# A change to a kernel

A Trainium2 kernel in raw Bass. Each change is traced through the code before it is run; then its result is given, and at the end why.

## The inputs

From the reference program:

~~~python
D_MODEL = 1024
BATCH = 1
SEQ = 1024
DEPTH = 2
N_MIXERS = 2
N_ATTN_LAYERS = (DEPTH + 1) // 2
N_POOL_LAYERS = DEPTH // 2
N_HEADS = 8
HEAD_DIM = D_MODEL // (2 * N_HEADS)
V_DIM = 2 * HEAD_DIM
QK_WIDTH = 2 * N_HEADS * HEAD_DIM
ROT_DIM = HEAD_DIM // 4
ROPE_THETA = 500000.0
Q_BLOCK = 128
SUBLN_EPS = 1e-5
POOL_WINDOWS = (2, 4, 8, 16)
N_POOL_GROUPS = len(POOL_WINDOWS)
POOL_GROUP_DIM = D_MODEL // N_POOL_GROUPS
N_GROUPS = 4
EXPERTS_PER_GROUP = 8
N_EXPERTS = N_GROUPS * EXPERTS_PER_GROUP
TOP_K = 2
D_EXPERT = D_MODEL // 2
MOE_BLOCK = 128
ROUTER_BIAS_SCALE = 0.01
DEEPNORM_ALPHA = (2 * DEPTH) ** 0.25
DEEPNORM_BETA = (8 * DEPTH) ** -0.25
LN_EPS = 1e-5
CHUNK = 64
EPS = 1e-6
ROPE_THETA_2 = 10000.0
RET_HEADS = 4
RET_HEAD_DIM = 64
RET_WIDTH = RET_HEADS * RET_HEAD_DIM
MLA_HEADS = 8
MLA_NOPE = 64
MLA_ROPE = 32
MLA_V = 64
MLA_WIDTH = MLA_HEADS * MLA_V
MLA_Q_RANK = 256
MLA_KV_RANK = 128
GLA_HEADS = 4
GLA_DK = 32
GLA_DV = 64
GLA_KWIDTH = GLA_HEADS * GLA_DK
def setup_inputs(seed=0):
    out = dict(first_inputs(seed))
    for name, value in second_inputs(seed + 1).items():
        if name != "x":
            out[name + "_2"] = value
    return out
def setup_inputs(seed=0):
    import zlib
    import numpy as np
    out = dict(_drawn_inputs(seed))
    spreads = {}
    factors = {'attn_lk1': 3.566,
     'attn_lq2': 4.2,
     'attn_sub_g': 4.379,
     'pool_scale': 6.112,
     'moe_b_grp_router': 6.973,
     'moe_b_exp_router': 5.045,
     'norm_w_2': 6.9,
     'ada_b_2': 2.87,
     'mla_q_norm_2': 8.0,
     'w_uq_2': 2.723,
     'mla_kv_norm_2': 8.0,
     'gla_b_g2_2': 8.0,
     'gla_norm_2': 8.0,
     'final_norm_2': 2.874}
    for name, (base, spread) in spreads.items():
        noise = np.random.default_rng([zlib.crc32(name.encode()), seed]).standard_normal(out[name].shape)
        drawn = base * np.exp(spread * noise) if base else spread * noise
        out[name] = jnp.asarray(drawn.astype(out[name].dtype))
    for name, factor in factors.items():
        out[name] = (out[name] * factor).astype(out[name].dtype)
    return out
~~~

## The kernel

This version passes the check below. Parts that the changes do not touch are left out, as marked.

~~~python
import math
from contextlib import ExitStack
import numpy as np
import concourse.bass as bass
from concourse import mybir
F32 = mybir.dt.float32
F32R = mybir.dt.float32r
I32 = mybir.dt.int32
F16 = mybir.dt.float16
ALU = mybir.AluOpType
ACT = mybir.ActivationFunctionType
AX = mybir.AxisListType
# ... lines 13 to 16 left out
KC = D // P
HALF = 512
HEADS = 8
HD = 64
VD = 2 * HD
QKV = 3 * D
ROT = HD // 4
LAMBDA_INIT = 0.8 - 0.6 * math.exp(0.0)
ALPHA = 4 ** 0.25
LN_EPS = 1e-5
RMS_EPS = 1e-6
NEG = -1.0e30
NOWHERE = 65536.0
GROUPS, PER_GROUP = 4, 8
EXPERTS = GROUPS * PER_GROUP
DE = D // 2
OVER = 2 * SEQ // P
BLOCKS = EXPERTS + OVER
BCOLS = BLOCKS + 2
POOL_WINDOWS = (2, 4, 8, 16)
PG = D // len(POOL_WINDOWS)
RH, RD = 4, 64
MH, NOPE, ROPE_D, MV = 8, 64, 32, 64
MQ = NOPE + ROPE_D
MQR, MKVR = 256, 128
GH, GDK, GDV, GRANK = 4, 32, 64, 16
CH = 64
COLS = {}
_at = 0
for _n, _w in (("rq", 256), ("rk", 256), ("rv", 256), ("rz", 256), ("mq", 256), ("mkv", 128), ("mkr", 32),
               ("mz", 512), ("gq", 128), ("gk", 128), ("gv", 256), ("gg", 16), ("gz", 256)):
    COLS[_n] = (_at, _at + _w)
    _at += _w
IN_COLS = _at
NCHUNK = 6
CW = IN_COLS // NCHUNK
def constant_parts():
    p = np.arange(P)[:, None]
    c = np.arange(P)[None, :]
    f = np.float32
    parts = {
        "ident": (p == c).astype(f),
        "causal": np.where(c > p, f(NEG), f(0)),
        "chunked": np.where((c >= CH) & (p < CH), f(NEG), f(0)),
        "before": (p < c).astype(f),
        "iota": np.broadcast_to(np.arange(P, dtype=f), (P, P)),
        "token": (p + P * np.arange(TILES)[None, :]).astype(f),
    }
    inv = f(500000.0) ** (-np.arange(0, ROT, 2, dtype=f) / f(ROT))
    ang = np.arange(SEQ, dtype=f)[:, None] * inv[None, :].astype(f)
    for name, t in (("rcos", np.cos(ang)), ("rsin", np.sin(ang))):
        parts[name] = t.astype(f).reshape(TILES, P, ROT // 2).transpose(1, 0, 2).reshape(P, -1)
    parts["inv"] = np.broadcast_to(f(10000.0) ** (-np.arange(RD // 2, dtype=f) / f(RD // 2)), (P, RD // 2))
    lg = np.log1p(-np.exp2(-5.0 - np.arange(RH, dtype=f))).astype(np.float64)
    j, i = np.arange(P)[:, None, None] % CH, np.arange(CH)[None, None, :]
    scale = RD ** -0.5
    parts["decay"] = (np.exp(lg[None, :, None] * np.abs(i - j)) * scale).reshape(P, -1)
    head = 2 * np.arange(2)[None, :, None] + (np.arange(P) // RD)[:, None, None]
    parts["rqw"] = np.exp(lg[head] * (np.arange(P)[None, None, :] % CH + 1.0)).reshape(P, -1)
    parts["rkw"] = np.exp(lg[None, :] * (CH - 1.0 - np.arange(P)[:, None] % CH)) * scale
    parts["ra"] = np.exp(CH * lg[head[:, :, 0]])
    parts["ghead"] = (p // GDK == np.arange(GH)[None, :]).astype(f)
    parts["scan"] = np.broadcast_to((np.arange(P) % CH != 0).astype(f), (P, P))
    parts["past"] = (np.arange(CH)[None, :] >= p % CH).astype(f)
    return {n: np.ascontiguousarray(a, dtype=f) for n, a in parts.items()}
def inverse_counts():
    t = np.arange(SEQ)
    return np.stack([1.0 / np.minimum(t + 1, w) for w in POOL_WINDOWS]).astype(np.float32).reshape(1, -1)
LINE, STEP, ROW = 64, 32, 2048
FIRST = 16512
FILLED = [0]
def lined(nc, stack, name, shape, dt=F32, wide=False):
    def take(label, size, *form):
        FILLED[0] += size
        t = stack.enter_context(nc.sbuf_tensor(label, *form))
        stack.callback(lambda: FILLED.__setitem__(0, FILLED[0] - size))
        return t
    size = -(-4 * math.prod(shape[1:]) // STEP) * STEP
    line = ROW if dt == F32R and size >= ROW and wide else LINE
    gap = -(FILLED[0] + FIRST) % line
    if size >= 256 and gap:
        take(f"{name}_gap", gap, [P, gap // 4], F32)
    return take(name, size, shape, dt)
class Phase:
    def __init__(self, nc, name):
        self.nc, self.name = nc, name
    def __enter__(self):
        self.stack = ExitStack()
        self.sems = []
        return self
    def sb(self, name, shape, dt=F32):
        return lined(self.nc, self.stack, f"{self.name}_{name}", shape, dt, self.name[:3] in ("qkv", "exp"))
    def ps(self, name, shape):
        return self.stack.enter_context(self.nc.psum_tensor(f"{self.name}_{name}", shape, F32))
    def sem(self, name):
        s = self.nc.alloc_semaphore(f"{self.name}_{name}")
        self.sems.append(s)
        return s
    def __exit__(self, *exc):
# ... lines 116 to 122 stand in the diff
    def __call__(self, ins):
        self.n += 1
        ins.then_inc(self.sem, 1)
        return ins
    def wait(self):
        self.eng.wait_ge(self.sem, self.base + self.n)
def rows(ap, i):
    return ap[i * P:(i + 1) * P, :] if isinstance(i, int) else ap[bass.ds(i * P, P), :]
SETTLED = []
def settle(eng):
    eng.sem_inc(SETTLED[-1], 1)
class Angles:
    def __init__(self, ph, K, positions, tabs):
        self.K, self.positions, self.tabs = K, positions, tabs
        n = RD // 2
        self.pi, self.pf = ph.sb("pos_i", [P, TILES], I32), ph.sb("pos_f", [P, TILES])
        self.ang, self.kf = ph.sb("ang", [P, TILES, n]), ph.sb("kf", [P, TILES, n])
        self.r, self.t = ph.sb("rest", [P, 2, TILES, n]), ph.sb("tabs", [P, 2, TILES, n])
        self.ki = ph.sb("ki", [P, TILES, n], I32)
        self.p_in, self.own, self.r_ready, self.t_ready, self.t_stored = (
            ph.sem(n) for n in ("p_in", "ang_own", "rest_ready", "tabs_ready", "tabs_stored"))
    def load(self, nc, sp):
        with nc.allow_non_contiguous_dma(reason="1024 positions"):
            sp.dma_start(self.pi[:, :], self.positions.rearrange("o (t p) -> p (o t)", p=P)).then_inc(self.p_in, 16)
    def reduce(self, dve):
        two_pi = 2 * math.pi
        c1 = 6.28125
        c2 = float(np.float32(np.round((two_pi - c1) * 2 ** 22) / 2 ** 22))
        c3 = two_pi - c1 - c2
        ch = Chain(dve, self.own)
        pf, ang, kf, ki = self.pf, self.ang, self.kf, self.ki
        shape = [P, TILES, RD // 2]
        def step(ins):
            ch(ins)
            ch.wait()
        dve.wait_ge(self.p_in, 16)
        step(dve.tensor_copy(pf[:, :], self.pi[:, :]))
        step(dve.tensor_tensor(ang[:, :, :], pf[:, :].unsqueeze(2).to_broadcast(shape),
                               self.K["inv"].unsqueeze(1).to_broadcast(shape), ALU.mult))
        for n, turn in enumerate((0.25, 0.0)):
            r = self.r[:, n, :, :]
            step(dve.tensor_scalar(kf[:, :, :], ang[:, :, :], 1.0 / two_pi, turn, ALU.mult, ALU.add))
            step(dve.tensor_copy(ki[:, :, :], kf[:, :, :]))
            step(dve.tensor_copy(kf[:, :, :], ki[:, :, :]))
            step(dve.scalar_tensor_tensor(r, kf[:, :, :], -c1, ang[:, :, :], ALU.mult, ALU.add))
            step(dve.scalar_tensor_tensor(r, kf[:, :, :], -c2, r, ALU.mult, ALU.add))
            step(dve.scalar_tensor_tensor(r, kf[:, :, :], -c3, r, ALU.mult, ALU.add))
            step(dve.tensor_scalar(r, r, turn * two_pi, None, ALU.add))
            for op, whole in ((ALU.is_gt, -1), (ALU.is_lt, 1)):
                step(dve.tensor_scalar(kf[:, :, :], r, -whole * math.pi, whole * two_pi, op, ALU.mult))
                step(dve.tensor_tensor(r, r, kf[:, :, :], ALU.add))
            dve.tensor_scalar(r, r, 3.1415925, -3.1415925, ALU.min, ALU.max).then_inc(self.r_ready, 1)
    def sines(self, act):
        act.wait_ge(self.r_ready, 2)
        act.activation(self.t[:, :, :, :], self.r[:, :, :, :], ACT.Sin).then_inc(self.t_ready, 1)
    def store(self, sp):
        sp.wait_ge(self.t_ready, 1)
        sp.dma_start(self.tabs, self.t[:, :, :, :]).then_inc(self.t_stored, 16)
        sp.wait_ge(self.t_stored, 16)
def part_hi(act, hi, src):
    return act.copy(hi, src)
def part_lo(dve, lo, src, hi):
    return dve.tensor_tensor(lo, src, hi.bitcast(F32), ALU.subtract)
def split_turn(t):
    return [2 * t - 2, 2 * t - 1] if 1 <= t <= TILES // 2 else []
class OutRows(Phase):
    EARLY = KC // 2
    def __init__(self, nc, name, src, place):
        super().__init__(nc, name)
        self.src, self.place = src, place
    def __enter__(self):
        super().__enter__()
        self.raw_in = [self.sem(f"raw_in{k}") for k in range(KC)]
        return self
    def raw(self, weights, k):
        n = k % self.EARLY
        return (self.place if k < self.EARLY else weights.raw["gate"])[:, n * D:(n + 1) * D]
    def load(self, sp, weights, ks):
        for k in ks:
            sp.dma_start(self.raw(weights, k), self.src[k * P:(k + 1) * P, :]).then_inc(self.raw_in[k], 16)
# ... lines 203 to 231 left out
    for _ in range(n):
# ... lines 233 to 803 left out
def with_constants(nc, stack, consts, body):
    parts = constant_parts()
    width = sum(a.shape[1] for a in parts.values())
# ... lines 807 to 812 left out
    SETTLED.append(nc.alloc_semaphore("settled"))
# ... lines 814 to 1114 left out
        before, iota_h = ph.sb("before_h", [P, P], F16), ph.sb("iota_h", [P, P], F16)
# ... lines 1116 to 1933 left out
def phase_project(nc, K, name, x, w_in, q_norm, w_uq, kv_norm, w_ukv, mod, tabs, proj, mq, mk, mkv, head, experts=None):
# ... lines 1935 to 1941 left out
    with Phase(nc, name) as ph:
# ... lines 1943 to 1993 left out
        def split_at(s, t):
            if s + 1 >= NP:
                return []
            if cb is not None and s == 0:
                return {4: [0, 1], 5: [2, 3, 4], 6: [5, 6, 7]}.get(t, [])
# ... lines 1999 to 3010 left out
def kernel(**inputs):
# ... lines 3012 to 3019 left out
    packed = np.concatenate(list(constant_parts().values()), axis=1)
# ... lines 3021 to 3028 left out
~~~

## The check

Each version is built for the chip and then run in the instruction-level simulator with its race detector on. The run must end, and the outputs must be finite and agree with the reference within bounds. A version can fail by a data race, a semaphore race, a deadlock, NaN or inf, wrong values, a read of memory that it has not written, or a refusal by the build. The simulator fills memory that was never written with NaN and refuses most reads of bytes that still belong to an earlier tile. The race detector takes semaphore waits and drains, with what follows from them, as order. Queue order serves between TensorE's matmuls and transposes, except in the row-tile case below; on another engine it does not order a compute instruction's write after an earlier compute instruction's read, whatever the distance. It also counts as data races, when nothing orders them, two engines on one PSUM bank and 32-partition quadrant, reads included; two matmuls from different row tiles of one tiling mode into one bank and quadrant; and two Pool instructions in which different Q7 cores both read or both write the same 16 partitions, the cores being counted from each operand's start partition. A wait on an engine's compute instruction covers its earlier compute instructions. Most reads of SBUF or PSUM bytes last written under another tensor's name are refused, padding included.

## Change 1, to the kernel above

~~~diff
--- before.py
+++ after.py
@@ -116,7 +116,6 @@
         self.stack.close()
         if exc[0] is None:
             self.nc.clear_and_free_semaphores(self.sems)
-            self.nc.all_engine_barrier()
 class Chain:
     def __init__(self, eng, sem, base=0):
         self.eng, self.sem, self.base, self.n = eng, sem, base, 0
~~~

### Trace

1. The diff has one hunk, in `Phase.__exit__`. It drops `self.nc.all_engine_barrier()`, which followed `self.nc.clear_and_free_semaphores(self.sems)`. No buffer, bank, shape or index changes. The semaphores touched are every one in a phase's `self.sems`, together with any later phase's semaphore that gets the same hardware number.

2. What remains on exit, in order: `self.stack.close()` releases the SBUF and PSUM names at trace time, then the clear is emitted, then the numbers return to the allocator. `self.stack.close()` callbacks such as `FILLED.__setitem__` are Python bookkeeping and emit nothing visible. After the clear, no printed line in `__exit__` makes any engine wait for it.

3. Who waits on the removed barrier? It held all five engines until the clearing engine had executed the clear. The engines have independent instruction streams and synchronize only through semaphores, as the Trainium skill's architecture overview states. A clear on one queue therefore does not hold back the first instruction of another queue in the next phase.

4. Does the next phase's entry supply an order? `Phase.__enter__` has `self.stack = ExitStack()`, `self.sems = []` and `return self`. `sem` calls `self.nc.alloc_semaphore(...)` and appends. Neither emits a wait or barrier. `OutRows.__enter__` only adds `raw_in0` to `raw_in7`. Nothing printed closes the question here.

5. First trip by hand, with a phase that holds `Angles`. Suppose its `p_in` receives a number S that the preceding phase just freed. In the earlier phase S ended at some value, say 16. The clearing engine has "S = 0" queued. SP, past the end of the earlier phase, issues `sp.dma_start(self.pi...)...then_inc(self.p_in, 16)`. DVE runs `dve.wait_ge(self.p_in, 16)`. If the clear is late, S is still 16 and DVE passes on the old increment, before the positions arrive. If the clear lands after the new increment, S goes from 32 to 0 and DVE waits for ever. If it lands first, all is well. All three are allowed.

6. A middle trip: `Chain.wait` asks `self.eng.wait_ge(self.sem, self.base + self.n)` with base 0 for `own`, so n = 1 after the first `tensor_copy`. A stale count on a reused number satisfies that at once. DVE is not normally the clearing engine's queue, so its own order gives nothing. The same holds for `OutRows.load`, where each `raw_in[k]` goes to 16 once: a DMA increment may land on either side of the clear.

7. Last trip: the final phase of the kernel has no successor phase to reuse its numbers, so the lost barrier matters less there. Its output stores are completed inside the phase, as `Angles.store` does with `sp.wait_ge(self.t_stored, 16)`; other stores are in lines left out.

8. Could data accesses race as well? The next phase's tiles take the SBUF that `stack.close()` released. Ordering of the old phase's accesses before the new ones now depends on what ended the body before `__exit__`. That earlier order is unchanged. Data trouble would follow only from a wait passing on a stale count, so it is secondary to the semaphore fault.

9. Does `settle(eng)` close it? It does `eng.sem_inc(SETTLED[-1], 1)` on a semaphore allocated once in `with_constants`, outside every phase's `self.sems`. It is an increment, not a wait, and no printed line waits on it at a phase boundary. Its callers are left out. It does not order the clear before another engine's first use.

10. Could the clear carry a trailing barrier, or could freed numbers be handed out late? The body of `clear_and_free_semaphores` and the allocator's order are not printed, and the Trainium skill does not say. The skill does give 256 semaphores per NeuronCore, so a many-phase kernel that frees them is built around reuse. This remains the one way to a pass.

11. Weighing: the first boundary at which a later phase reuses a freed number has a clear not ordered with that phase's increments and waits on the other engines. A detector that works from ordering reports this whatever the timing. A hang or stale data needs an unlucky schedule and ranks below. The forecast is a semaphore race between the clear and the next phase's increments or waits.

Verdict before the run: it fails with a semaphore race (chance of passing: 12 in 100).

### Result

The version failed with a semaphore race.

~~~text
SemaphoreRace: SP (I-2262) increments semaphore 122:diff_k_in from 0 to 16 but is not ordered after Pool (I-2258), which cleared it: on hardware the increment may land before that and be discarded.
~~~

## Why change 1 failed

Another version passed the same check. Against the failing version:

~~~diff
--- before.py
+++ after.py
@@ -97,6 +97,7 @@
     if size >= 256 and gap:
         take(f"{name}_gap", gap, [P, gap // 4], F32)
     return take(name, size, shape, dt)
+CLEARED = {}
 class Phase:
     def __init__(self, nc, name):
         self.nc, self.name = nc, name
@@ -109,13 +110,15 @@
     def ps(self, name, shape):
         return self.stack.enter_context(self.nc.psum_tensor(f"{self.name}_{name}", shape, F32))
     def sem(self, name):
-        s = self.nc.alloc_semaphore(f"{self.name}_{name}")
+        oldest = min(self.nc.free_semaphores, key=lambda n: (CLEARED.get(n, -1), n))
+        s = self.nc.alloc_semaphore(f"{self.name}_{name}", num=oldest)
         self.sems.append(s)
         return s
     def __exit__(self, *exc):
         self.stack.close()
         if exc[0] is None:
             self.nc.clear_and_free_semaphores(self.sems)
+            CLEARED.update((s.num, len(CLEARED) and max(CLEARED.values()) + 1) for s in self.sems)
 class Chain:
     def __init__(self, eng, sem, base=0):
         self.eng, self.sem, self.base, self.n = eng, sem, base, 0
~~~

`Phase.__exit__` queues the clear through `self.nc.clear_and_free_semaphores(self.sems)` and gives the numbers back. With `self.nc.all_engine_barrier()` gone, no printed line makes another engine wait for it. The next phase's `self.nc.alloc_semaphore(...)` can take a freed number at once. The message shows this on semaphore 122: Pool (I-2258) cleared it, then SP (I-2262) raised it, now `diff_k_in`, from 0 to 16 with no order between the two. The 0 shows that the clear came first in the simulated run, so the fault is the missing order.

The deciding rule is in the message: an increment must be ordered after the clear. The Trainium skill's architecture overview agrees that engines run in parallel and synchronize only through semaphores. On a chip the clear could wipe the increment, leaving a waiter stuck; not run.

The repair does not restore the barrier. `oldest = min(self.nc.free_semaphores, ...)` with `num=oldest` picks never-cleared numbers first, then the earliest cleared, using the stamps in `CLEARED`. By the time a number returns, waits in the phases between have likely ordered its clear before the new use. The pass indicates a real order and not a silenced check, though it rests on those phases, which are not printed.

The trace in hindsight. The forecast was right, for the right cause. Steps 3 to 5 decided it: no wait after the clear, none in `__enter__`, and a reused number raised by SP, the shape of the reported pair. The reuse in step 5 was a supposition ("Suppose"); its pair on `p_in` was an example, and the reported one is `diff_k_in`. Step 10 left open whether freed numbers are handed out late; the result shows that 122 came back undelayed, and the repair adds just that delay. Step 8 rested on unseen body ends and an unseen builder call for "That earlier order is unchanged"; the repaired version also lacks the barrier and passes, so the simulator finds no data race there. Step 9's `settle` callers were left out, and the message shows that they did not order this pair.

To carry over. When a barrier after a semaphore clear is removed, check for each freed number whether its next increment or wait on another engine is ordered after the clear by some other wait, and how soon the allocator can hand the number out again.
